# A change to a kernel

A Trainium2 kernel in raw Bass. Each change is traced through the code before it is run; then its result is given, and at the end why.

## The inputs

From the reference program:

~~~python
D_MODEL = 1024
BATCH = 1
SEQ = 1024
DEPTH = 2
GRID_W = 64
CTX_LEN = 256
EPS = 1e-6
NEG_INF = -1e30
HEAD_DIM = 64
N_Q_HEADS = (D_MODEL // 2) // HEAD_DIM
N_KV_HEADS = N_Q_HEADS // 4
Q_GROUP = N_Q_HEADS // N_KV_HEADS
WINDOW = 128
BLOCK = 128
ROPE_BASE = 10000.0
ATT_WIDTH = N_Q_HEADS * HEAD_DIM
KV_WIDTH = N_KV_HEADS * HEAD_DIM
GM_WIDTH = D_MODEL // 2
GM_GROUPS = 8
GM_GROUP_DIM = GM_WIDTH // GM_GROUPS
CHUNK = 128
Q_END = ATT_WIDTH
KV_END = Q_END + 2 * KV_WIDTH
IN_WIDTH = KV_END + 2 * GM_WIDTH
MIX_WIDTH = ATT_WIDTH + GM_WIDTH
POOL_SIZES = (2, 4, 8, 16)
POOL_GROUPS = len(POOL_SIZES)
POOL_GROUP_DIM = D_MODEL // POOL_GROUPS
D_FF_DENSE = 256 * ((8 * D_MODEL // 3 + 255) // 256)
N_EXPERTS = 8
TOP_K = 2
D_FF_EXPERT = 7 * D_MODEL // 2
N_EVEN = (DEPTH + 1) // 2
N_ODD = DEPTH // 2
kernel_name = "hybrid_window_gmlp_pool_moe_dit"
_drawn_inputs = setup_inputs
def setup_inputs(seed: int = 0) -> dict:
    key = jax.random.key(seed)
    ks = jax.random.split(key, 24)
    D = D_MODEL
    f32 = jnp.float32
    nrm = lambda k, shp, s: jax.random.normal(k, shp, f32) * s
    return {
        "x": nrm(ks[0], (BATCH, SEQ, D), 1.0),
        "c": nrm(ks[1], (BATCH, D), 1.0),
        "ctx": nrm(ks[2], (BATCH, CTX_LEN, D), 1.0),
        "c_ctx": nrm(ks[3], (D,), 1.0),
        "w_ada": nrm(ks[4], (DEPTH, D, 6 * D), D ** -0.5),
        "b_ada": nrm(ks[5], (DEPTH, 6 * D), 0.02),
        "w_in": nrm(ks[6], (N_EVEN, D, IN_WIDTH), D ** -0.5),
        "attn_sink": nrm(ks[7], (N_EVEN, N_Q_HEADS), 1.0),
        "gm_gain": 1.0 + nrm(ks[8], (N_EVEN, GM_WIDTH), 0.1),
        "gm_w_s": nrm(ks[9], (N_EVEN, GM_GROUPS, CHUNK, CHUNK), CHUNK ** -0.5),
        "gm_b_s": 1.0 + nrm(ks[10], (N_EVEN, GM_GROUPS, CHUNK), 0.1),
        "w_out": nrm(ks[11], (N_EVEN, MIX_WIDTH, D), MIX_WIDTH ** -0.5),
        "ffn_w_gate": nrm(ks[12], (N_EVEN, D, D_FF_DENSE), D ** -0.5),
        "ffn_w_up": nrm(ks[13], (N_EVEN, D, D_FF_DENSE), D ** -0.5),
        "ffn_w_down": nrm(ks[14], (N_EVEN, D_FF_DENSE, D), D_FF_DENSE ** -0.5),
        "pool_w": nrm(ks[15], (N_ODD, POOL_GROUPS, POOL_GROUP_DIM, POOL_GROUP_DIM), POOL_GROUP_DIM ** -0.5),
        "pool_scale": 1.0 + nrm(ks[16], (N_ODD, D), 0.1),
        "router_w": nrm(ks[17], (N_ODD, D, N_EXPERTS), D ** -0.5),
        "moe_w_gate": nrm(ks[18], (N_ODD, N_EXPERTS, D, D_FF_EXPERT), D ** -0.5),
        "moe_w_up": nrm(ks[19], (N_ODD, N_EXPERTS, D, D_FF_EXPERT), D ** -0.5),
        "moe_w_down": nrm(ks[20], (N_ODD, N_EXPERTS, D_FF_EXPERT, D), D_FF_EXPERT ** -0.5),
        "final_gain": 1.0 + nrm(ks[21], (D,), 0.1),
    }
def setup_inputs(seed=0):
    import zlib
    import numpy as np
    out = dict(_drawn_inputs(seed))
    spreads = {}
    factors = {'attn_sink': 31.127}
    for name, (base, spread) in spreads.items():
        noise = np.random.default_rng([zlib.crc32(name.encode()), seed]).standard_normal(out[name].shape)
        drawn = base * np.exp(spread * noise) if base else spread * noise
        out[name] = __import__('jax').numpy.asarray(drawn.astype(out[name].dtype))
    for name, factor in factors.items():
        out[name] = (out[name] * factor).astype(out[name].dtype)
    return out
~~~

## The kernel

This version passes the check below. Parts that the changes do not touch are left out, as marked.

~~~python
from contextlib import ExitStack
import numpy as np
import concourse.bass as bass
from concourse import mybir
P = 128
D = 1024
SEQ = 1024
CTX_LEN = 256
DEPTH = 2
GRID_W = 64
EPS = 1e-6
NEG_INF = -1e30
HEAD = 64
Q_HEADS = D // 2 // HEAD
# ... lines 15 to 17 left out
GM_GROUPS = 8
WINDOW = 128
POOL_SIZES = (2, 4, 8, 16)
# ... lines 21 to 23 left out
N_EXPERTS = 8
TOP_K = 2
# ... lines 26 to 31 stand in the diff
CHUNK_FF = 256
FB = CHUNK_FF // P
TOKENS = 512
TILES_PASS = TOKENS // P
# ... lines 36 to 77 left out
    def sem(name):
        used.append(nc.alloc_semaphore(f"{phase}_{name}"))
        return used[-1]
    ctx.callback(clear)
    return sem
def modulation_phase(nc, mod, dram, keep, first_load):
    F, R = mybir.dt.float32, mybir.dt.float32r
    ACT, ALU = mybir.ActivationFunctionType, mybir.AluOpType
    ctx = ExitStack()
    with ctx:
        def sb(n, s, d=F):
            return ctx.enter_context(nc.sbuf_tensor(f"mod_{n}", s, d))
# ... lines 90 to 94 left out
        sem = phase_semaphores(nc, ctx, "mod")
# ... lines 96 to 105 left out
        eps = sb("eps", [P, 1])
        root = sb("root", [P, TX + TC])
        rstd = sb("rstd", [P, TX + TC])
# ... lines 109 to 141 left out
        def _(pe):
# ... lines 143 to 152 left out
            def columns(n):
# ... lines 154 to 180 left out
        def _(act):
# ... lines 182 to 184 left out
            for g, (first, tiles, _) in enumerate(GROUPS):
# ... lines 186 to 191 left out
                act.activation(root[:, first:first + tiles], sums[:, first:first + tiles], ACT.Sqrt, scale=1.0 / D,
                               bias=eps[:, 0:1]).then_inc(rooted, 1)
# ... lines 194 to 253 left out
def projection_phase(nc, w_in, w_ada, dram, keep):
    F, R = mybir.dt.float32, mybir.dt.float32r
    ACT, ALU = mybir.ActivationFunctionType, mybir.AluOpType
    ctx = ExitStack()
    with ctx:
        def sb(n, s, d=F):
            return ctx.enter_context(nc.sbuf_tensor(f"proj_{n}", s, d))
# ... lines 261 to 265 left out
        sem = phase_semaphores(nc, ctx, "proj")
        W = 256
        w_hi = [sb(f"w_hi{i}", [P, KD, W], R) for i in range(2)]
        def in_place(n, s):
            raw = nc.alloc_sbuf_tensor_at(f"proj_raw_{n}", s, F, offset=nc.sbuf_base)
            return sb(n, s, R), raw
# ... lines 272 to 285 left out
        summed, pick_ok, vec_mm, vec_out = (sem(n) for n in ("summed", "pick_ok", "vec_mm", "vec_out"))
# ... lines 287 to 496 left out
def attention_phase(nc, sink, w_ada, dram, keep):
    F, R = mybir.dt.float32, mybir.dt.float32r
    ACT, ALU, AX = mybir.ActivationFunctionType, mybir.AluOpType, mybir.AxisListType
    ctx = ExitStack()
    with ctx:
        def sb(n, s, d=F):
            return ctx.enter_context(nc.sbuf_tensor(f"att_{n}", s, d))
        def ps(n, s):
            return ctx.enter_context(nc.psum_tensor(f"att_{n}_ps", s, F))
        sem = phase_semaphores(nc, ctx, "att")
        CTX = TC * P
        GROUP = Q_HEADS // (KV_WIDTH // HEAD)
# ... lines 509 to 548 left out
        def _(pe):
            def score(s):
                n, h = STEPS[s]
                first, last, at = band(n)
                side = h // GROUP
# ... lines 554 to 577 left out
            def value(g, quarter):
                n, h = STEPS[g * GROUP]
                first, last, _ = band(n)
                side = h // (Q_HEADS // 2)
# ... lines 582 to 655 left out
        def _(act):
# ... lines 657 to 669 left out
            def copy_turned(s):
# ... lines 671 to 676 left out
                act.activation(prob_t[g % 2][:, 0:keys // P, h, :],
                               turn_ps[:, FAR:FAR + keys].rearrange("p (a q) -> p a q", q=P), ACT.Copy).then_inc(copied, 1)
# ... lines 679 to 685 left out
        def _(pool):
            for s, (n, h) in enumerate(STEPS):
                first, last, _ = band(n)
# ... lines 689 to 695 stand in the diff
    with ctx:
        def sb(n, s, d=F):
            return ctx.enter_context(nc.sbuf_tensor(f"mix_{n}", s, d))
        def ps(n, s):
            bank = ctx.enter_context(nc.psum_tensor(f"mix_{n}_ps", [P, 512], F))
# ... lines 701 to 703 left out
        sem = phase_semaphores(nc, ctx, "mix")
        GM = D // 2
        KB = 2
        BLOCKS = KD // KB
# ... lines 708 to 728 stand in the diff
        vec_ps, col_ps, gate_ps = y_ps[0], y_ps[2][:, 0:4 * VEC_ROWS].rearrange("p (j r) -> p j r", r=VEC_ROWS), (y_ps[3], y_ps[1])
        w_s_ld, gain_ld, vec_ld, bias_ld, x_ld = sem("w_s_ld"), sem("gain_ld"), sem("vec_ld"), sem("bias_ld"), [sem(f"x_ld{i}") for i in range(2)]
        w_ld, w_rounded, w_split = [sem(f"w_ld{b}") for b in range(BLOCKS)], sem("w_rounded"), sem("w_split")
        made, vec_mm, vec_ok, col_mm, gate_mm, gate_ok, mod_st = (
            sem(n) for n in ("made", "vec_mm", "vec_ok", "col_mm", "gate_mm", "gate_ok", "mod_st"))
        w_turned, w_copied, summed, rooted, rstd_ok, v_ok, mixed, gm_ok = (
            sem(n) for n in ("w_turned", "w_copied", "summed", "rooted", "rstd_ok", "v_ok", "mixed", "gm_ok"))
# ... lines 736 to 746 stand in the diff
        def _(sp):
            sp.dma_start(w_s[:, :, :], gm["w_s"].rearrange("a g t s -> t (a g) s")).then_inc(w_s_ld, 16)
            sp.dma_start(gain[:, :], gm["gain"][0, :].partition_broadcast(P)).then_inc(gain_ld, 16)
            blocks = gm["w_out"].rearrange("a (k p) f -> p (a k) f", p=P)
            for b in range(BLOCKS):
                k = slice(b * KB, (b + 1) * KB)
                sp.dma_start(w_raw[:, k, :], blocks[:, k, :]).then_inc(w_ld[b], 16)
                if b == 0:
                    at = 0
                    for layer, vectors in ((0, range(2, 6)), (1, range(6))):
                        rows = b_ada[layer, vectors[0] * D:(vectors[-1] + 1) * D].rearrange("(r d) -> r d", d=512)
# ... lines 758 to 773 stand in the diff
            pool.memset(first[:, :, :], 0.0).then_inc(made, 1)
            pool.wait_ge(made, 1)
            pool.memset(first[0:1, 0, :], 1.0)
# ... lines 777 to 789 stand in the diff
                for half in range(2):
                    row = 2 * i + half
                    pe.matmul(vec_ps[0:VEC_ROWS, :], keep["pick"][:, VEC_ROWS - 1 - row:2 * VEC_ROWS - 1 - row],
                              keep["mod_sum"][:, i - PROJ_VECTORS, half * 512:(half + 1) * 512],
                              start=(row == 2 * PROJ_VECTORS), stop=False)
            pe.matmul(vec_ps[0:VEC_ROWS, :], keep["ident"][0:VEC_ROWS, 0:VEC_ROWS], keep["vec_part"][:, :], start=False, stop=True)\
              .then_inc(vec_mm, 1)
# ... lines 797 to 803 left out
            for g in range(GM_GROUPS):
                if g >= 2:
                    pe.wait_ge(gm_ok, g - 1)
                pe.matmul(gm_ps[g % 2][:, :, :], w_s_t[:, g, :], keep["v_gm"][:, :, g * HEAD:(g + 1) * HEAD],
                          start=True, stop=True).then_inc(mixed, 1)
# ... lines 809 to 816 left out
            def turn(t):
                if t == 0:
                    pe.wait_ge(gm_ok, GM_GROUPS)
                if t >= 2:
                    pe.wait_ge(cat_split, 2 * (t - 1))
# ... lines 822 to 827 stand in the diff
                    pe.wait_ge(w_split, BLOCKS)
                    pe.wait_ge(gate_ok, 3)
# ... lines 830 to 835 stand in the diff
                        pe.matmul(bank[:, :], cat_hi[t % 2][:, k, :], w_hi[:, k, cols], start=(k == 0), stop=False)
                        pe.matmul(bank[:, :], cat_hi[t % 2][:, k, :], w_lo[:, k, cols], start=False, stop=False)
# ... lines 838 to 845 left out
        def _(act):
            act.wait_ge(summed, 2)
            act.activation(root[:, :], v_sum[:, :], ACT.Sqrt, scale=1.0 / GM, bias=eps[:, 0:1]).then_inc(rooted, 1)
            def round_w(b):
                k = slice(b * KB, (b + 1) * KB)
# ... lines 851 to 856 stand in the diff
            for b in range(1, BLOCKS):
                round_w(b)
            def round_cat(t):
                for half in range(2):
# ... lines 861 to 864 left out
                    act.activation(cat_hi[t % 2][:, 4 * half:4 * half + 4, :], by_feature(t, half), ACT.Copy)\
# ... lines 866 to 884 stand in the diff
            dve.memset(eps[:, :], EPS).then_inc(summed, 1)
            dve.tensor_tensor(v_sum[:, :], keep["v_sums"][:, :, 0], keep["v_sums"][:, :, 1], ALU.add).then_inc(summed, 1)
            dve.wait_ge(rooted, 1)
            dve.reciprocal(rstd[:, :], root[:, :]).then_inc(rstd_ok, 1)
# ... lines 889 to 891 left out
                dve.scalar_tensor_tensor(keep["v_gm"][:, t, :], keep["v_gm"][:, t, :], rstd[:, t:t + 1], gain[:, :],
                                         ALU.mult, ALU.mult).then_inc(v_ok, 1)
            def rest_w(b):
                k = slice(b * KB, (b + 1) * KB)
                dve.wait_ge(w_rounded, b + 1)
                dve.tensor_tensor(w_lo[:, k, :], w_raw[:, k, :], w_hi[:, k, :].bitcast(F), ALU.subtract).then_inc(w_split, 1)
            def vectors():
                dve.wait_ge(vec_mm, 1)
                dve.tensor_tensor(vec[:, :], vec_ps[0:VEC_ROWS, :], vec_bias[:, :], ALU.add).then_inc(vec_ok, 1)
# ... lines 901 to 937 left out
            for i, (layer, vector) in enumerate(REST_VECTORS):
                if vector >= 3:
                    cols = keep["ffn_cols"] if layer == 0 else keep["moe_cols"]
# ... lines 941 to 943 left out
            x.then_inc(gate_ok, 1)
# ... lines 945 to 953 stand in the diff
    F, R = mybir.dt.float32, mybir.dt.float32r
    ACT, ALU = mybir.ActivationFunctionType, mybir.AluOpType
    ctx = ExitStack()
    with ctx:
        def sb(n, s, d=F):
            return ctx.enter_context(nc.sbuf_tensor(f"pool_{n}", s, d))
# ... lines 960 to 964 left out
        sem = phase_semaphores(nc, ctx, "pool")
# ... lines 966 to 968 left out
        band, edge, weights, x_norm = (keep[n] for n in ("pool_band", "pool_edge", "pool_weights", "xn_rows"))
        shift, scale, gate, scales = (sb(n, [P, D]) for n in ("shift", "scale", "gate", "scales"))
# ... lines 971 to 979 left out
        gated = sb("gated", [P, D])
        sums, root, rstd = (sb(n, [P, 2 * TX]) for n in ("sums", "root", "rstd"))
        eps = sb("eps", [P, 1])
# ... lines 983 to 986 left out
        mod_ld, out_ld, x_st = (sem(n) for n in ("mod_ld", "out_ld", "x_st"))
# ... lines 988 to 1168 left out
def routing_phase(nc, router_w, dram, keep):
    F, I = mybir.dt.float32, mybir.dt.int32
    ACT, ALU, AX = mybir.ActivationFunctionType, mybir.AluOpType, mybir.AxisListType
    ctx = ExitStack()
    with ctx:
        def sb(n, s, d=F):
            return ctx.enter_context(nc.sbuf_tensor(f"route_{n}", s, d))
# ... lines 1176 to 1180 left out
        sem = phase_semaphores(nc, ctx, "route")
        E = N_EXPERTS
        router = sb("router", [P, KD, E])
        before = sb("before", [P, P])
        ones = sb("ones", [P, P])
        expert_of = sb("expert_of", [P, E])
# ... lines 1187 to 1282 left out
        def _(act):
            for i in range(2 * KD):
                k = i % KD
                act.wait_ge(turned, i + 1)
                act.activation(h[i][:, :], turn_ps[i % 3][:, :], ACT.Identity, scale=keep["moe_cols"][:, 0, k:k + 1],
                               bias=keep["moe_cols"][:, 1, k:k + 1]).then_inc(h_ok, 1)
# ... lines 1289 to 1387 left out
            dve.tensor_copy(keep["table"][:, :, :], table_f[0:1, :, :])
# ... lines 1389 to 1392 left out
def output_phase(nc, final_gain, dram, keep, out):
    F, I = mybir.dt.float32, mybir.dt.int32
    ACT, ALU = mybir.ActivationFunctionType, mybir.AluOpType
    ctx = ExitStack()
    with ctx:
        def sb(n, s, d=F):
            return ctx.enter_context(nc.sbuf_tensor(f"out_{n}", s, d))
        sem = phase_semaphores(nc, ctx, "out")
        EARLY = keep["out_early"].shape[1]
        N = TX + TILES_PASS
# ... lines 1403 to 1405 left out
        sums, root, rstd = (sb(n, [P, N]) for n in ("sums", "root", "rstd"))
        eps, warm = sb("eps", [P, 1]), sb("warm", [P, 1])
        ld, eps_ok, squared, rooted, ready, done = (sem(n) for n in ("ld", "eps_ok", "squared", "rooted", "ready", "done"))
        x_ld = keep["early_ld"] + [sem(f"x_ld{t}") for t in range(EARLY, TX)]
        stored, summed, written = sem("stored"), sem("summed"), sem("written")
# ... lines 1411 to 1440 left out
        def _(act):
            act.wait_ge(eps_ok, 1)
            act.activation(warm[:, :], eps[:, :], ACT.Sqrt)
            for t in range(N):
# ... lines 1445 to 1449 left out
                act.activation(root[:, t:t + 1], sums[:, t:t + 1], ACT.Sqrt, scale=1.0 / D, bias=eps[:, 0:1]).then_inc(rooted, 1)
        @block.vector
        def _(dve):
            dve.memset(eps[:, :], EPS).then_inc(eps_ok, 1)
            dve.wait_ge(ld, 16)
            for t in range(N):
                dve.wait_ge(rooted, t + 1)
# ... lines 1457 to 1463 stand in the diff
    gate_w, up_w, down_w = weights
    ctx = ExitStack()
    with ctx:
        def sb(n, s, d=F):
            return ctx.enter_context(nc.sbuf_tensor(f"{name}_{n}", s, d))
        def ps(n):
            return ctx.enter_context(nc.psum_tensor(f"{name}_{n}", [P, TOKENS], F))
        def in_place(n, s):
# ... lines 1472 to 1487 stand in the diff
        y_t = sb("y_t", [P, KD, TOKENS])
        if y_out is None:
            y_out = sb("y_out", [P, TILES_PASS, D])
# ... lines 1491 to 1494 left out
        g_loaded, u_loaded, d_loaded = ([sem(f"{n}_ld{i}") for i in range(2)] for n in "gud")
        x_loaded, all_stored = (sem(n) for n in ("x_ld", "all_st"))
        aside_ld = sem("aside_ld") if aside else None
# ... lines 1498 to 1500 left out
        x_turned, x_rounded, x_whole, x_split = (sem(n) for n in ("x_t", "x_rnd", "x_wh", "x_spl"))
# ... lines 1502 to 1507 stand in the diff
            return table is not None and width == P
        S0 = 0 if table is None else 16
        FETCHED = 0 if table is None else 1
        def wait_stored(eng, p, t):
            if table is not None or p:
                eng.wait_ge(y_stored[t], p * 16 + S0)
        weighed = sem("weighed") if table is not None else None
        scattered = sem("scattered") if table is not None else None
# ... lines 1516 to 1585 left out
        def _(sp):
            def pick(w, expert, lo_row, rows, lo_col, cols):
# ... lines 1588 to 1590 left out
            def load_in(p, c, par, expert):
                n = p * C + c
                sp.wait_ge(u_done, (n - 1) * FB + U0)
                sp.dma_start(raw_g[par][:, :, :], pick(gate_w, expert, 0, D, c * CHUNK_FF, CHUNK_FF)
                             .rearrange("(k p) f -> p k f", p=P)).then_inc(g_loaded[par], 16)
                sp.dma_start(raw_u[par][:, :, :], pick(up_w, expert, 0, D, c * CHUNK_FF, CHUNK_FF)
                             .rearrange("(k p) f -> p k f", p=P)).then_inc(u_loaded[par], 16)
# ... lines 1598 to 1601 left out
            def expert_of(p):
                if table is None:
                    return 0
                return sp.value_load(table[0:1, 0, bass.ds(p, 1)], min_val=0, max_val=gate_w.shape[0] - 1)
            def one_pass(p):
                expert = expert_of(p)
                def step(c, par):
                    load_in(p, c, par, expert)
                    load_down(p, c - 1, 1 - par, expert)
                chunk_pairs(sp, p, 1, C - 1, step)
# ... lines 1612 to 1618 stand in the diff
            pool.sem_inc(x_turned, X0)
            def fetch(p):
                pool.wait_ge(x_turned, p * KD + X0)
                for t in range(TILES_PASS):
                    rows_of(pool, p, t, x_rows[:, t, :]).then_inc(x_loaded, 16)
            def add_result(p):
                for t in range(TILES_PASS):
# ... lines 1626 to 1628 left out
                    pool.dma_start(y_rows(p, t), y_out[:, t, :], accum_op=ALU.add).then_inc(done[t], 16)
# ... lines 1630 to 1663 left out
            if table is not None:
                fetch(0)
                pool.memset(y_out[:, :, :], 0.0).then_inc(scattered, 1)
                pool.wait_ge(scattered, 1)
# ... lines 1668 to 1673 stand in the diff
                    follows = pool.value_load(table[0:1, 1, bass.ds(p + 1, 1)], min_val=0, max_val=len(WIDTHS))
                    with pool.If(follows > 0):
# ... lines 1676 to 1678 left out
            if aside:
                pool.wait_ge(aside_ld, 16 * len(aside))
        @block.tensor
        def _(pe):
            pe.sem_inc(u_done, U0)
            pe.sem_inc(y_done, Y0)
            def turn_rows(p, k):
                if k == 0:
                    if table is not None or p:
                        pe.wait_ge(x_loaded, (p + FETCHED) * TILES_PASS * 16)
                    pe.wait_ge(silu_done, p * C * FB + H0)
                    pe.wait_ge(h_whole, p * C * FB + H0)
                if k >= 4:
                    pe.wait_ge(x_whole, p * KD + k - 3)
                for t in range(TILES_PASS):
                    last = pe.transpose(x_ps[k % 4][:, t * P:(t + 1) * P], x_rows[:, t, k * P:(k + 1) * P],
                                        ident[:, :])
                last.then_inc(x_turned, 1)
# ... lines 1697 to 1753 left out
            def hidden_few(p, c, par):
                n = p * C + c
                early = type(c) is int and c < 2
# ... lines 1757 to 1798 left out
            def pass_of_few(p):
# ... lines 1800 to 1809 left out
                pe.sem_inc(y_turned, KD)
                return leaving
            def one_pass(p, width, narrow):
# ... lines 1813 to 1818 left out
                chunk_pairs(pe, p, 1, C - 1, step)
                leaving = pe.mark_branch_hint_location() if table is not None else None
# ... lines 1821 to 1828 stand in the diff
            act.sem_inc(silu_done, H0)
            act.sem_inc(y_left, O0)
            def round_up(n, par, raw, hi, loaded, rounded, freed, count):
                act.wait_ge(freed, count)
                act.wait_ge(loaded[par], (n - par) * 8 + 16)
                act.activation(hi[par][:, :, :], raw[par][:, :, :], ACT.Copy).then_inc(rounded, 1)
# ... lines 1835 to 1858 left out
            def ready_tokens(p):
                act.wait_ge(u_done, p * C * FB + U0)
                act.wait_ge(h_split, p * C * FB + H0)
                for k in range(KD):
                    act.wait_ge(x_turned, p * KD + k + 1 + X0)
                    act.wait_ge(x_split, p * KD + k - 1 + 2)
                    act.activation(x_full[:, k % 2, :], x_ps[k % 4][:, :], ACT.Identity,
                                   scale=columns[:, 0, k:k + 1], bias=columns[:, 1, k:k + 1]).then_inc(x_whole, 1)
                    act.wait_ge(x_whole, p * KD + k + 1)
                    act.activation(x[:, k, 0, :], x_full[:, k % 2, :], ACT.Copy).then_inc(x_rounded, 1)
# ... lines 1869 to 1894 left out
            def one_pass(p, width, narrow):
# ... lines 1896 to 1915 left out
                for t in range(TILES_PASS):
                    if t < tiles:
                        act.wait_ge(y_turned, p * KD + 2 * t + 1 + T0)
                        wait_stored(act, p, t)
                        if table is not None:
                            act.wait_ge(weighed, p + 1)
                        act.activation(y_out[:, t, 0:D // 2], y_ps[2 * t % 4][:, :], ACT.Copy, scale=weight_at(t))\
# ... lines 1923 to 1929 stand in the diff
                ready_tokens(0)
            each_width(act, "act", one_pass)
            ran = passes if table is None else act.value_load(table[0:1, 0, 15:16], min_val=1, max_val=passes)
            for t in range(TILES_PASS):
                act.wait_ge(y_stored[t], ran * 16 + S0 - 16 if table is not None else (passes - 1) * 16)
            act.sem_inc(all_stored, 1)
        @block.vector
        def _(dve):
# ... lines 1938 to 1940 left out
            else:
                dve.sem_inc(y_added, A0)
            dve.sem_inc(g_split, W0)
            dve.sem_inc(u_split, W0)
# ... lines 1945 to 1995 left out
            def split_tokens(p, k):
                dve.wait_ge(x_rounded, p * KD + k + 1)
                dve.tensor_tensor(x[:, k, 1, :], x_full[:, k % 2, :], x[:, k, 0, :].bitcast(F),
                                  ALU.subtract).then_inc(x_split, 1)
            def whole_few(p, c, par):
                n = p * C + c
                dve.wait_ge(silu_done, (n + 1) * FB + H0)
                gated = h_full[:, par, 0:CHUNK_FF]
# ... lines 2004 to 2033 left out
            def one_pass(p, width, narrow):
# ... lines 2035 to 2039 left out
                def step(c, par, share=2, rest_next=True):
# ... lines 2041 to 2054 left out
                    else:
                        rest_hidden(p, c, par, 0, width)
# ... lines 2057 to 2062 stand in the diff
                    rest_hidden(p, c, par, 1, width)
                    if share:
# ... lines 2065 to 2083 left out
                else:
                    dve.wait_ge(y_added, (p + 1) * C * KD + A0)
                    dve.sem_inc(y_whole, 1)
                tiles = -(-width // P)
                for t in range(tiles):
                    dve.wait_ge(y_turned, p * KD + 2 * t + 2 + T0)
                    wait_stored(dve, p, t)
                    if table is not None:
                        dve.wait_ge(weighed, p + 1)
                    dve.tensor_scalar(y_out[:, t, D // 2:D], y_ps[(2 * t + 1) % 4][:, :], weight_at(t), None, ALU.mult)\
                       .then_inc(y_right, TILES_PASS - tiles + 1 if t == tiles - 1 else 1)
                return leaving
# ... lines 2096 to 2104 stand in the diff
def backbone(nc, a, tables, out):
    F, R, I = mybir.dt.float32, mybir.dt.float32r, mybir.dt.int32
    dram = dict(tables)
    for name, shape, dtype in (("pool_mod", [4, D], F), ("x2", [SEQ, D], F), ("x3", [SEQ + TOKENS, D], F),
                               ("xn", [SEQ + TOKENS, D], F)):
        dram[name] = nc.dram_tensor(f"scratch_{name}", shape, dtype).ap()
    outer = ExitStack()
    with outer:
        outer.enter_context(nc.allow_non_contiguous_dma(reason="small vectors and tables, one number to a partition"))
        def sb(stack, n, s, d=F):
            return stack.enter_context(nc.sbuf_tensor(n, s, d))
        keep = {
            "ident": sb(outer, "ident", [P, P]),
            "ffn_cols": sb(outer, "ffn_cols", [P, 3, KD]),
# ... lines 2119 to 2124 left out
            "token_now": sb(outer, "token_now", [P, TILES_PASS], I),
            "tokens": sb(outer, "tokens", [P, TX], I),
            "table": sb(outer, "table", [1, 2, MAX_PASSES_PAD], I),
        }
# ... lines 2129 to 2134 stand in the diff
            keep["c_silu"] = left.enter_context(nc.sbuf_tensor("c_silu", [P, 2, KD], F))
            with right:
                with tokens_side:
                    for name in ("x_hi", "x_lo"):
                        keep[name] = tokens_side.enter_context(nc.sbuf_tensor(name, [P, KD, SEQ + CTX_LEN], R))
                    keep["w_first_raw"] = nc.alloc_sbuf_tensor_at("w_first_raw", [P, KD, CHUNK_FF], F, offset=nc.sbuf_base)
                    keep["w_first_lo"] = tokens_side.enter_context(nc.sbuf_tensor("w_first_lo", [P, KD, CHUNK_FF], R))
                    keep["first_ld"] = outer.enter_context(nc.semaphore("first_ld"))
                    def first_load(sp):
# ... lines 2144 to 2151 stand in the diff
                        keep[f"{name}_at"] = nc.sbuf_top
                    projection_phase(nc, a["w_in"], a["w_ada"], dram, keep)
# ... lines 2154 to 2165 stand in the diff
            return pool.dma_start(to, dram["xn"][(p * TILES_PASS + t) * P:(p * TILES_PASS + t + 1) * P, :])
        groups = len(POOL_SIZES)
        pooling, wide = ExitStack(), D // groups
        with pooling:
            keep["dense_rows"] = sb(pooling, "dense_rows", [P, TILES_PASS, D])
            keep["dense_stored"] = [pooling.enter_context(nc.semaphore(f"dense_stored{t}")) for t in range(TILES_PASS)]
# ... lines 2172 to 2177 left out
            tables_aside = (
                (keep["pool_band"][:, :, :, :], dram["band"].rearrange("g e s t -> s g e t")),
                (keep["pool_edge"][:, :, :, :], dram["edge"].rearrange("g e s t -> s g e t")),
                (keep["pool_weights"][:, :, :, :], a["pool_w"].rearrange("a g (c p) d -> p (a g) c d", p=P)),
                *((dram["xn"][SEQ + i * P:SEQ + (i + 1) * P, :].rearrange("p (k q) -> p k q", q=P),
# ... lines 2183 to 2189 stand in the diff
            routing_phase(nc, a["router_w"], dram, keep)
        def slot_tile(pool, p, t, to):
# ... lines 2192 to 2194 left out
            pool.sem_inc(gathered, 1)
# ... lines 2196 to 2234 left out
        return nc.dram_tensor(name, a.shape, mybir.dt.from_np(a.dtype), kind="ExternalInput").ap()
    for name in _INS:
        aps[name] = declare(f"in_{name}", np.ascontiguousarray(inputs[name]))
    for name, table in constants().items():
# ... lines 2239 to 2243 left out
~~~

## The check

Each version is built for the chip and then run in the instruction-level simulator with its race detector on. The run must end, and the outputs must be finite and agree with the reference within bounds. A version can fail by a data race, a semaphore race, a deadlock, NaN or inf, wrong values, a read of memory that it has not written, or a refusal by the build. The simulator fills memory that was never written with NaN and refuses most reads of bytes that still belong to an earlier tile.

## Change 1, to the kernel above

~~~diff
--- before.py
+++ after.py
@@ -26,6 +26,7 @@
 REST_VECTORS = [(0, v) for v in range(2, 6)] + [(1, v) for v in range(6)]
 PROJ_VECTORS = 5
 VEC_ROWS = 2 * len(REST_VECTORS)
+FFN_X_FROM = 80 * 1024
 KD = D // P
 TX = SEQ // P
 TC = CTX_LEN // P
@@ -689,7 +690,7 @@
                 row = prob[s % PROBS][:, 0:last - first + CTX]
                 pool.wait_ge(inverse_ok, s + 1)
                 pool.tensor_scalar(row, row, inverse[s % 3][:, 0:1], None, ALU.mult).then_inc(scaled, 1)
-def mixer_output_phase(nc, b_ada, gm, dram, keep):
+def mixer_output_phase(nc, b_ada, gm, ffn_w, dram, keep):
     F, R = mybir.dt.float32, mybir.dt.float32r
     ACT, ALU = mybir.ActivationFunctionType, mybir.AluOpType
     ctx = ExitStack()
@@ -708,21 +709,24 @@
         w_hi = sb("w_hi", [P, KD, D], R)
         w_raw = nc.alloc_sbuf_tensor_at("mix_w_raw", [P, KD, D], F, offset=nc.sbuf_base)
         w_lo = sb("w_lo", [P, KD, D], R)
-        first = sb("first", [VEC_ROWS, 2, P])
+        first = ctx.enter_context(nc.sbuf_tensor("mix_first", [VEC_ROWS, 2, P], F, side="right"))
         vec_bias = sb("vec_bias", [VEC_ROWS, 512])
         vec = sb("vec", [VEC_ROWS, 512])
+        gated = nc.alloc_sbuf_tensor_at("mix_gated", [P, D], F, offset=nc.sbuf_base)
         w_s = sb("w_s", [P, GM_GROUPS, P])
-        w_s_t = sb("w_s_t", [P, GM_GROUPS, P])
-        bias = sb("bias", [P, GM_GROUPS])
+        w_s_t = nc.alloc_sbuf_tensor_at("mix_w_s_t", [P, GM_GROUPS, P], F, offset=keep["x_first_at"] + TILES_PASS * D * 4)
         gain = sb("gain", [P, GM])
-        eps = sb("eps", [P, 1])
-        v_sum, root, rstd = sb("v_sum", [P, TX]), sb("root", [P, TX]), sb("rstd", [P, TX])
+        bias, eps, v_sum, root, rstd, ssum, sroot, srstd = (
+            ctx.enter_context(nc.sbuf_tensor(f"mix_{n}", [P, w], F, side="right"))
+            for n, w in (("bias", GM_GROUPS), ("eps", 1), ("v_sum", TX), ("root", TX), ("rstd", TX), ("ssum", TX),
+                         ("sroot", TX), ("srstd", TX)))
         cat_hi = [sb(f"cat_hi{i}", [P, KD, P], R) for i in range(2)]
         cat_lo = [sb(f"cat_lo{i}", [P, KD, P], R) for i in range(2)]
-        gated = sb("gated", [P, D])
-        x_new = [sb(f"x_new{i}", [P, D]) for i in range(2)]
-        x_norm = [keep["x_first"][:, t, :] for t in range(TILES_PASS)] + [sb(f"x_norm{i}", [P, D])[:, :] for i in range(2)] * 2
-        ssum, sroot, srstd = (sb(n, [P, TX]) for n in ("ssum", "sroot", "srstd"))
+        x_new, x_late = ([nc.alloc_sbuf_tensor_at(f"mix_{n}{i}", [P, D], F, offset=keep["v_gm_at"] + (2 * j + i) * D * 4)
+                          for i in range(2)] for j, n in enumerate(("x_new", "x_norm")))
+        x_norm = [keep["x_first"][:, t, :] for t in range(TILES_PASS)] + [x_late[i][:, :] for i in range(2)] * 2
+        TOKENS_AT = {4: ((), (0,)), 5: ((1,), (2, 3)), 6: ((4, 5), (6, 7))}
+        ffn_x, ffn_x_raw, ffn_cols = keep["ffn_x"], keep["ffn_x_raw"], keep["ffn_cols"]
         gm_ps = [ps(f"gm{i}", [P, TX, HEAD]) for i in range(2)]
         turn_ps = [ps(f"turn{i}", [P, 4, P]) for i in range(2)]
         y_ps = [ps(f"y{i}", [P, 512]) for i in range(4)]
@@ -736,11 +740,14 @@
         turned, cat_rounded, cat_split, y_mm, y_read, x_ok, squared, s_root, s_rstd, x_normed = (
             sem(n) for n in ("turned", "cat_rounded", "cat_split", "y_mm", "y_read", "x_ok", "squared", "s_root",
                              "s_rstd", "x_normed"))
-        x_st = [sem(f"x_st{i}") for i in range(2)]
+        x_st = keep["x_st"]
+        tok_turned, tok_whole, tok_rounded, tok_split = (sem(n) for n in ("tok_turned", "tok_whole", "tok_rounded", "tok_split"))
+        tok_ps = [b.rearrange("p t h -> p (t h)") for b in gm_ps]
         def stores(t):
             return 16 * sum(1 if i < TILES_PASS else 2 for i in range(t % 2, t + 1, 2))
         def by_feature(t, half):
             return keep["att"][:, :, t * P:(t + 1) * P] if half == 0 else turn_ps[t % 2][:, :, :]
+        assert nc.sbuf_base <= keep["ffn_x_at"] and keep["ffn_x_at"] + KD * 2 * (TOKENS + CHUNK_FF) * 4 <= nc.sbuf_top
         block = ctx.enter_context(nc.Block())
         x_tiles = gm["x"].rearrange("a (t p) d -> (a t) p d", p=P)
         @block.sync
@@ -758,16 +765,27 @@
                         sp.dma_start(vec_bias[at:at + 2 * len(vectors), :], rows).then_inc(vec_ld, 16)
                         at += 2 * len(vectors)
                     sp.dma_start(bias[:, :], gm["b_s"].rearrange("a g t -> t (a g)")).then_inc(bias_ld, 16)
+            def store(t):
+                sp.wait_ge(x_normed, t + 1)
+                sp.dma_start(dram["x2"][t * P:(t + 1) * P, :], x_new[t % 2][:, :]).then_inc(x_st[t % 2], 16)
+                if t >= TILES_PASS:
+                    sp.dma_start(dram["xn"][t * P:(t + 1) * P, :], x_norm[t]).then_inc(x_st[t % 2], 16)
+            sp.wait_ge(mixed, GM_GROUPS)
             for t in range(TX):
                 if t >= 2:
+                    store(t - 2)
                     sp.wait_ge(x_st[t % 2], stores(t - 2))
-                    sp.wait_ge(x_normed, t - 1)
                 sp.dma_start(x_new[t % 2][:, :], x_tiles[t]).then_inc(x_ld[t % 2], 16)
                 if t == 1:
+                    for side, w in enumerate(ffn_w):
+                        sp.dma_start(keep["ffn_first_raw"][:, :, side, :],
+                                     w[0, 0:D, 0:CHUNK_FF].rearrange("(k p) f -> p k f", p=P)).then_inc(keep["ffn_first_ld"], 16)
                     sp.wait_ge(vec_ok, 1)
                     halves = dram["pool_mod"].rearrange("v (h d) -> (v h) d", h=2)
                     sp.dma_start(halves[0:6, :], vec[8:14, :]).then_inc(mod_st, 16)
                     sp.dma_start(halves[6:8, :], vec[18:20, :]).then_inc(mod_st, 16)
+            for t in range(TX - 2, TX):
+                store(t)
             sp.wait_ge(mod_st, 32)
         @block.gpsimd
         def _(pool):
@@ -777,13 +795,6 @@
             pool.memset(first[0:2, 1, :], 1.0).then_inc(made, 1)
             pool.wait_ge(made, 2)
             pool.memset(first[0:1, 1, :], 0.0).then_inc(made, 1)
-            for t in range(TX):
-                pool.wait_ge(x_normed, t + 1)
-                pool.dma_start(dram["x2"][t * P:(t + 1) * P, :], x_new[t % 2][:, :]).then_inc(x_st[t % 2], 16)
-                if t >= TILES_PASS:
-                    pool.dma_start(dram["xn"][t * P:(t + 1) * P, :], x_norm[t]).then_inc(x_st[t % 2], 16)
-            for i in range(2):
-                pool.wait_ge(x_st[i], stores(TX - 2 + i))
         @block.tensor
         def _(pe):
             for i in range(PROJ_VECTORS, len(REST_VECTORS)):
@@ -822,6 +833,15 @@
                 for j in range(4):
                     x = pe.transpose(turn_ps[t % 2][:, j, :], keep["u"][:, t, j * P:(j + 1) * P], keep["ident"][:, :])
                 x.then_inc(turned, 1)
+            def turn_tokens(k):
+                if k == 0:
+                    pe.wait_ge(x_normed, TILES_PASS)
+                if k >= 2:
+                    pe.wait_ge(tok_whole, k - 1)
+                for t in range(TILES_PASS):
+                    x = pe.transpose(tok_ps[k % 2][:, t * P:(t + 1) * P], keep["x_first"][:, t, k * P:(k + 1) * P],
+                                     keep["ident"][:, :])
+                x.then_inc(tok_turned, 1)
             def project(t):
                 pe.wait_ge(cat_split, 2 * t + 2)
                 if t == 0:
@@ -830,6 +850,9 @@
                 if t >= 2:
                     pe.wait_ge(y_read, t - 1)
                 for half in range(2):
+                    if t in TOKENS_AT:
+                        for k in TOKENS_AT[t][half]:
+                            turn_tokens(k)
                     bank = y_ps[2 * (t % 2) + half]
                     cols = slice(half * 512, (half + 1) * 512)
                     for k in range(KD):
@@ -851,6 +874,7 @@
                 act.wait_ge(w_ld[b], 16)
                 act.activation(w_hi[:, k, :], w_raw[:, k, :], ACT.Copy).then_inc(w_rounded, 1)
             round_w(0)
+            act.wait_ge(vec_mm, 1)
             for i in range(2):
                 act.wait_ge(w_turned, i + 1)
                 act.activation(w_s_t[:, 4 * i:4 * i + 4, :], turn_ps[i][:, :, :], ACT.Copy).then_inc(w_copied, 1)
@@ -866,19 +890,28 @@
                        .then_inc(cat_rounded, 1)
             def norm(t):
                 act.wait_ge(x_ok, t + 1)
-                if t < TILES_PASS:
-                    act.wait_ge(vec_mm, 1)
-                elif t >= TILES_PASS + 2:
+                if t >= TILES_PASS + 2:
                     act.wait_ge(x_st[t % 2], stores(t - 2))
                 act.activation(x_norm[t], x_new[t % 2][:, :], ACT.Square, accum_out=ssum[:, t:t + 1]).then_inc(squared, 1)
                 act.wait_ge(squared, t + 1)
                 act.activation(sroot[:, t:t + 1], ssum[:, t:t + 1], ACT.Sqrt, scale=1.0 / D, bias=eps[:, 0:1]).then_inc(s_root, 1)
                 act.wait_ge(s_rstd, t + 1)
                 act.activation(x_norm[t], x_new[t % 2][:, :], ACT.Copy, scale=srstd[:, t:t + 1]).then_inc(x_normed, 1)
+            def ready_tokens(k):
+                if k == 0:
+                    act.wait_ge(gate_ok, 1)
+                act.wait_ge(tok_turned, k + 1)
+                act.activation(ffn_x_raw[:, k, 1, :], tok_ps[k % 2][:, :], ACT.Identity, scale=ffn_cols[:, 0, k:k + 1],
+                               bias=ffn_cols[:, 1, k:k + 1]).then_inc(tok_whole, 1)
+                act.wait_ge(tok_whole, k + 1)
+                act.activation(ffn_x[:, k, 0, :], ffn_x_raw[:, k, 1, :], ACT.Copy).then_inc(tok_rounded, 1)
             round_cat(0)
             for t in range(TX):
                 if t + 1 < TX:
                     round_cat(t + 1)
+                for ks in TOKENS_AT.get(t, ()):
+                    for k in ks:
+                        ready_tokens(k)
                 norm(t)
         @block.vector
         def _(dve):
@@ -945,9 +978,16 @@
             for half in range(2):
                 dve.wait_ge(gate_mm, half + 1)
                 dve.tensor_copy(keep["gate0"][:, half * 512:(half + 1) * 512], gate_ps[half][:, :]).then_inc(gate_ok, 1)
+            def split_tokens(k):
+                dve.wait_ge(tok_rounded, k + 1)
+                dve.tensor_tensor(ffn_x[:, k, 1, :], ffn_x_raw[:, k, 1, :], ffn_x[:, k, 0, :].bitcast(F), ALU.subtract)\
+                   .then_inc(tok_split, 1)
             for t in range(TX):
                 if t + 1 < TX:
                     rest_cat(t + 1)
+                for ks in TOKENS_AT.get(t, ()):
+                    for k in ks:
+                        split_tokens(k)
                 add(t)
                 norm(t)
 def pool_phase(nc, pool_scale, ident, dram, keep):
@@ -1457,7 +1497,7 @@
                 dve.reciprocal(rstd[:, t:t + 1], root[:, t:t + 1]).then_inc(ready, 1)
                 dve.wait_ge(ready, t + 1)
                 dve.scalar_tensor_tensor(x[t], x[t], rstd[:, t:t + 1], gain[:, :], ALU.mult, ALU.mult).then_inc(done, 1)
-def expert_mlp_phase(nc, name, shape, weights, columns, ident, rows_of, y_rows, table, aside=None, gate_row=None, results=None, y_out=None, last_stored=None, x_rows=None):
+def expert_mlp_phase(nc, name, shape, weights, columns, ident, rows_of, y_rows, table, aside=None, gate_row=None, results=None, y_out=None, last_stored=None, x_rows=None, early=None):
     F, R = mybir.dt.float32, mybir.dt.float32r
     ACT, ALU, AX = mybir.ActivationFunctionType, mybir.AluOpType, mybir.AxisListType
     passes, C = shape
@@ -1472,16 +1512,19 @@
             raw = nc.alloc_sbuf_tensor_at(f"{name}_raw_{n}", s, F, offset=nc.sbuf_base)
             return sb(n, s, R), raw
         sem = phase_semaphores(nc, ctx, name)
+        if x_rows is None:
+            x_rows = sb("x_rows", [P, TILES_PASS, D])
         gu_hi = [sb(f"gu_hi{i}", [P, KD, 2, CHUNK_FF], R) for i in range(2)]
-        gu_lo, raw_gu = zip(*(in_place(f"gu_lo{i}", [P, KD, 2, CHUNK_FF]) for i in range(2)))
+        second = in_place("gu_lo1", [P, KD, 2, CHUNK_FF])
+        d_hi = [sb(f"d_hi{i}", [P, FB, D], R) for i in range(2)]
+        d_lo, raw_d = zip(*(in_place(f"d_lo{i}", [P, FB, D]) for i in range(2)))
+        if early is not None:
+            assert nc.sbuf_base == early["ffn_x_at"], (nc.sbuf_base, early["ffn_x_at"])
+        x = sb("x", [P, KD, 2, TOKENS], R)
+        gu_lo, raw_gu = zip(in_place("gu_lo0", [P, KD, 2, CHUNK_FF]), second)
         g_hi, u_hi = ([w[:, :, side, :] for w in gu_hi] for side in range(2))
         g_lo, u_lo = ([w[:, :, side, :] for w in gu_lo] for side in range(2))
         raw_g, raw_u = ([w[:, :, side, :] for w in raw_gu] for side in range(2))
-        d_hi = [sb(f"d_hi{i}", [P, FB, D], R) for i in range(2)]
-        d_lo, raw_d = zip(*(in_place(f"d_lo{i}", [P, FB, D]) for i in range(2)))
-        if x_rows is None:
-            x_rows = sb("x_rows", [P, TILES_PASS, D])
-        x = sb("x", [P, KD, 2, TOKENS], R)
         h_full = sb("h_full", [P, FB, TOKENS])
         x_full = h_full
         h = [sb(f"h{i}", [P, FB, 2, TOKENS], R) for i in range(2)]
@@ -1502,6 +1545,7 @@
         g_done, u_done, silu_done, h_whole, h_rounded, h_split = (sem(n) for n in ("g_mm", "u_mm", "silu", "h_wh", "h_rnd", "h_spl"))
         halves_added, y_whole = sem("halves"), sem("y_wh")
         y_done, y_added, y_turned, y_left, y_right = (sem(n) for n in ("y_mm", "y_add", "y_t2", "y_l", "y_r"))
+        X_STORED = 16 * (TX - TILES_PASS + TILES_PASS // 2) if early is not None else 0
         gate_loaded = sem("gate_ld") if table is not None else None
         gate_all = y_t[:, 0:2, :].rearrange("p a b -> p (a b)")
         def few(width):
@@ -1612,7 +1656,12 @@
                 if has_next(p):
                     load_in(p + 1, 0, parity(p + 1, 0), expert_of(p + 1))
                 load_down(p, C - 1, parity(p, C - 1), expert)
-            load_in(0, 0, 0, expert_of(0))
+            if early is None:
+                load_in(0, 0, 0, expert_of(0))
+            else:
+                sp.wait_ge(early["ffn_first_ld"], 32)
+                sp.sem_inc(g_loaded[0], 16)
+                sp.sem_inc(u_loaded[0], 16)
             each_pass(sp, one_pass)
         @block.gpsimd
         def _(pool):
@@ -1668,6 +1717,8 @@
                 for t, rows in enumerate(results.spare_rows):
                     pool.dma_start(rows, y_out[:, t, :]).then_inc(y_stored[t], 16)
             if table is None:
+                for stored in early["x_st"]:
+                    pool.wait_ge(stored, X_STORED)
                 each_pass(pool, one_pass)
             else:
                 with pool.Fori(0, passes - 1) as p:
@@ -1821,8 +1872,11 @@
                 down(p, C - 1, parity(p, C - 1), width, narrow, has_next(p))
                 turn_result(p, width, narrow)
                 return leaving
-            for k in range(KD):
-                turn_rows(0, k)
+            if early is None:
+                for k in range(KD):
+                    turn_rows(0, k)
+            else:
+                pe.sem_inc(x_turned, KD)
             each_width(pe, "pe", one_pass)
         @block.scalar
         def _(act):
@@ -1923,7 +1977,8 @@
                            .then_inc(y_left, TILES_PASS - tiles + 1 if t == tiles - 1 else 1)
                 return leaving
             if table is None:
-                ready_tokens(0)
+                act.sem_inc(x_whole, KD)
+                act.sem_inc(x_rounded, KD)
             round_g(0, 0, 0)
             round_u(0, 0, 0)
             if table is not None:
@@ -2057,6 +2112,9 @@
                     whole(p, c, 1, width, narrow)
                     if share == 1:
                         dve.wait_ge(y_turned, p * KD + T0)
+                        if early is not None and p == 0:
+                            for stored in early["x_st"]:
+                                dve.wait_ge(stored, X_STORED)
                     if share:
                         for db in range(2):
                             add(p, c - 1, db, cols, share == 1)
@@ -2096,9 +2154,11 @@
             if table is not None:
                 rest_g(0, 0, 0)
                 rest_u(0, 0, 0)
-            for k in range(KD):
-                split_tokens(0, k)
-            if table is None:
+            if table is not None:
+                for k in range(KD):
+                    split_tokens(0, k)
+            else:
+                dve.sem_inc(x_split, KD)
                 rest_g(0, 0, 0)
                 rest_u(0, 0, 0)
             each_width(dve, "dve", one_pass)
@@ -2129,6 +2189,8 @@
         picked = outer.enter_context(nc.semaphore("picked"))
         gathered = outer.enter_context(nc.semaphore("gathered"))
         named = outer.enter_context(nc.semaphore("named"))
+        keep["x_st"] = [outer.enter_context(nc.semaphore(f"x_st{i}")) for i in range(2)]
+        keep["ffn_first_ld"] = outer.enter_context(nc.semaphore("ffn_first_ld"))
         right, right_short, left, tokens_side = ExitStack(), ExitStack(), ExitStack(), ExitStack()
         with left:
             keep["attn_cols"] = left.enter_context(nc.sbuf_tensor("attn_cols", [P, 4, KD], F))
@@ -2144,8 +2206,10 @@
                         piece = a["w_in"].rearrange("a (k p) f -> p (a k) f", p=P)[:, :, KV_END:KV_END + CHUNK_FF]
                         sp.dma_start(keep["w_first_raw"][:, :, :], piece).then_inc(keep["first_ld"], 16)
                     modulation_phase(nc, a, dram, keep, first_load)
-                    for name, shape in (("pick", [P, 2 * VEC_ROWS - 1]), ("vec_part", [VEC_ROWS, 512]), ("u", [P, TX, D // 2]), ("v_gm", [P, TX, D // 2]), ("v_sums", [P, TX, 2])):
+                    for name, shape in (("v_gm", [P, TX, D // 2]), ("u", [P, TX, D // 2]), ("v_sums", [P, TX, 2]),
+                                        ("pick", [P, 2 * VEC_ROWS - 1]), ("vec_part", [VEC_ROWS, 512])):
                         keep[name] = right.enter_context(nc.sbuf_tensor(name, shape, F, side="right"))
+                        keep[f"{name}_at"] = nc.sbuf_top
                     for name, shape, dtype in (("q_parts", [P, Q_HEADS, SEQ], R), ("k_parts", [P, 4, SEQ + CTX_LEN], R),
                                                ("v", [P, TX + TC, KV_WIDTH], F)):
                         keep[name] = right_short.enter_context(nc.sbuf_tensor(name, shape, dtype, side="right"))
@@ -2154,12 +2218,19 @@
                 keep["gate0"] = left.enter_context(nc.sbuf_tensor("gate0", [P, D], F))
                 keep["att"] = left.enter_context(nc.sbuf_tensor("att", [P, Q_HEADS // 2, SEQ], F))
                 x_first_at = nc.sbuf_base
+                keep["x_first_at"] = x_first_at
                 keep["x_first"] = nc.alloc_sbuf_tensor_at("x_first", [P, TILES_PASS, D], F, offset=x_first_at)
+                pool_tables = len(POOL_SIZES) * (3 * P + D // len(POOL_SIZES) // P * (D // len(POOL_SIZES))) * 4
+                keep["ffn_x_at"] = x_first_at + TILES_PASS * D * 4 + pool_tables + FFN_X_FROM
+                keep["ffn_x"] = nc.alloc_sbuf_tensor_at("ffn_x_early", [P, KD, 2, TOKENS], R, offset=keep["ffn_x_at"])
+                keep["ffn_x_raw"] = nc.alloc_sbuf_tensor_at("ffn_x_raw", [P, KD, 2, TOKENS], F, offset=keep["ffn_x_at"])
+                keep["ffn_first_raw"] = nc.alloc_sbuf_tensor_at("ffn_first_raw", [P, KD, 2, CHUNK_FF], F,
+                                                                offset=keep["ffn_x_at"] + KD * 2 * TOKENS * 4)
                 with nc.sbuf_tensor("mod_sum", [P, len(REST_VECTORS) - PROJ_VECTORS, D], F) as keep["mod_sum"]:
                     with right_short:
                         attention_phase(nc, a["attn_sink"], a["w_ada"], dram, keep)
                     mixer_output_phase(nc, a["b_ada"], {"x": a["x"], "w_s": a["gm_w_s"], "b_s": a["gm_b_s"], "gain": a["gm_gain"],
-                                                        "w_out": a["w_out"]}, dram, keep)
+                                                        "w_out": a["w_out"]}, (a["ffn_w_gate"], a["ffn_w_up"]), dram, keep)
         def tile_rows(y):
             return lambda p, t: y[bass.ds((p * TILES_PASS + t) * P, P), :]
         def token_tile(pool, p, t, to):
@@ -2183,7 +2254,7 @@
                    keep["ident"][:, :].unsqueeze(1).to_broadcast([P, KD, P])) for i in range(TILES_PASS)))
             expert_mlp_phase(nc, "ffn", (SEQ // TOKENS, FF_DENSE // CHUNK_FF), (a["ffn_w_gate"], a["ffn_w_up"], a["ffn_w_down"]),
                              keep["ffn_cols"], keep["ident"], token_tile, tile_rows(dram["x2"]), None, tables_aside,
-                             y_out=keep["dense_rows"], last_stored=keep["dense_stored"], x_rows=keep["x_first"])
+                             y_out=keep["dense_rows"], last_stored=keep["dense_stored"], x_rows=keep["x_first"], early=keep)
             keep["pool_h_hi"] = nc.alloc_sbuf_tensor_at("pool_h_hi", [P, TX, D], R, offset=nc.sbuf_base)
             keep["xn_rows"] = sb(pooling, "xn_rows", [P, TX, D])
             pool_phase(nc, a["pool_scale"], keep["ident"], dram, keep)
~~~

### Trace

1. Hunks in order:
- `FFN_X_FROM` = 81920 bytes.
- The mixer takes `ffn_w`. `first` and the small vectors move to the right side, `gated` lies over `w_s`, `w_s_t` over the tail of `mod_sum`, and `x_new`/`x_late` over `v_gm`.
- New `tok_*` semaphores; `tok_ps` views `gm_ps`; an assert is added.
- SP takes the stores from the pool queue, and also loads `ffn_first_raw`.
- PE gains `turn_tokens`, ACT `ready_tokens` and an earlier `vec_mm` wait, DVE `split_tokens`.
- The expert phase reorders its buffers and takes `early`. SP replaces the first `load_in`, and PE, ACT and DVE the pass-0 token work, by `sem_inc`; pool and DVE wait on `x_st`.
- `backbone` adds outer semaphores, reorders the right side, and places the early tensors.

2. Does `w_s_t` destroy live data? `mod_sum` is [P, 5, 1024] fp32, 20480 bytes at `x_first_at`. `w_s_t` starts at +16384 and is 4096 bytes, exactly vector 4 of `mod_sum`. Its readers are the matmuls ending in `.then_inc(vec_mm, 1)`. ACT now runs `act.wait_ge(vec_mm, 1)` before copying into `w_s_t`. Those matmuls wait on nothing from this copy. `x_first` covers bytes 0 to 16383, and its first writer, `norm(0)`, is later on ACT. The removed wait in `norm` is covered.

3. Does `gated` collide with `w_s`? Both are 4096 bytes. PE transposes `w_s` early. The products that feed `gated` come from `project`, later on PE, and the Trainium skill's TensorE page says matmuls start and complete in program order. DVE writes `gated` after seeing those products. This closes.

4. `x_new` and `x_late` over `v_gm`: `v_gm` is 8*512*4 = 16384 bytes, four 4096-byte tiles. It is the first right-side allocation, and `keep[f"{name}_at"] = nc.sbuf_top` is read directly after it. The last readers are the group matmuls counted by `mixed`; `sp.wait_ge(mixed, GM_GROUPS)` precedes the first `x_new` load. `x_late` is first written by `norm(4)`, after `x_ok`, hence after a load. Nothing before `mixed` needs x tiles, so the wait closes no cycle.

5. Stores. At t = 2, SP runs `store(0)` (waits `x_normed` 1), waits `x_st[0]` for 16, then reloads slot 0. At t = 6, `store(4)` adds two increments and the wait is stores(4) = 16*(1+1+2) = 64. At the end `store(6)` and `store(7)` bring each semaphore to 96. ACT at t = 6 waits 64 before rewriting `x_late[0]`, which only the full set of earlier stores can give, because `store(6)` needs that very `norm`. `X_STORED` = 16*(4+2) = 96 agrees.

6. Space in the mixer. From `x_first_at`: `mod_sum` 20480, `w_hi` 32768, `w_lo` 32768, `vec_bias` and `vec` 4096, `w_s` 4096, `gain` 2048, `cat_hi` and `cat_lo` 16384; sum 112640. `ffn_x_at` is +16384, plus 4*(384+512)*4 = 14336, plus 81920 = 112640. The assert `nc.sbuf_base <= keep["ffn_x_at"]` holds with equality. The early area takes 16*768*4 = 49152, ending at +161792. The right side holds 32768 + 64 + 160 + 2048 + 1024 + 8*32 = 36320 with padding to 32 bytes, so the assert needs +198112 under the top.

7. Space in the dense phase. Before `x`: `gu_hi` 32768, `gu_lo1` 16384, `d_hi` 16384, `d_lo` 16384 = 81920, equal to `FFN_X_FROM`. The assert on `ffn_x_at` then asks for a phase base of +30720. The lines that set that base are left out; 16384 for `x_first` plus 14336 for tables fits that base. From there `x` 32768, `gu_lo0` 16384, `h_full` 4096, `h` 16384, `y_t` 16384 end at +198656. These are the former buffers reordered, so their total has not grown. If it fits, the 198112 of step 6 fits too. `ffn_first_raw` at +32768 from `ffn_x_at` is exactly `gu_lo0`, with the same shape and strides.

8. Can the dense phase overwrite `x_new` while unawaited stores still read it? `v_gm` is the top 16384 bytes. `h` ends at +182272 and `y_t` is the next 16384 to +198656, so only `y_t` can reach that area. The first write to `y_t` is the add under `share == 1`; ahead of it DVE waits each `x_st` for `X_STORED` at p = 0. The DRAM side: the pool queue waits the same before `each_pass`, so its fetch of `xn` rows 512 on and its accumulation into `x2` follow the stores.

9. Token turning on PE, trip by trip. `project(4)`: half 1 turns k = 0 after `x_normed` 4. Those four norms need tiles 0 to 3, already projected. `project(5)`: half 0 turns k = 1; half 1 turns k = 2 (wait `tok_whole` 1) and 3 (wait 2). `tok_whole` 2 comes from ACT's `ready_tokens(1)` at t = 5, after `round_cat(6)`, which needs `turn(6)`. Is `turn(6)` before `project(5)` on PE? That loop is left out. `turn(t)` waits only `cat_split` 2*(t-1), tiles up to t-2, which fits turning one tile ahead, as ACT and DVE also run ahead with `round_cat(t + 1)` and `rest_cat(t + 1)`. With that order there is no cycle; the printed lines show none.

10. `project(6)`: k = 4, 5 wait `tok_whole` 3, 4, given at ACT's t = 5; k = 6, 7 wait 5, 6, given by `ready_tokens(4)` and `(5)` at t = 6 after `round_cat(7)`. DVE at t = 6 does `rest_cat(7)`, splits 4 to 7, then `add(6)`. Splits wait only on ACT, and `ready_tokens` waits for no `add(6)`. All eight splits precede `add(6)`.

11. PSUM. `tok_ps` reuses the `gm_ps` banks, 8*64 = 512 fp32. Their DVE readers finish before `pe.wait_ge(gm_ok, GM_GROUPS)` in `turn(0)`. Bank k%2 is rewritten after `tok_whole` k-1, thus after the read of k-2. Transposes stand before the `y_ps` group of a half and use other banks, so no open group loses its bits under the PSUM page's first-matmul rule.

12. Values. ACT writes whole tokens to `ffn_x_raw[:, k, 1, :]`, waits `tok_whole`, and writes the rounded part at index 0. DVE subtracts in place at index 1 after `tok_rounded`. This is the layout of `x[:, k, 0]` and `x[:, k, 1]`. Scale and bias are the columns the dense phase used; `gate_ok` ≥ 1 follows the column writes, and the later `gate_ok` increments come from the same engine.

13. Handover. SP waits `ffn_first_ld` for 32, both loads, then gives `g_loaded[0]` and `u_loaded[0]` 16 each. The next increment on parity 0 is chunk 2, whose load waits for `u_done` of chunk 0, hence after ACT used 16. `x_turned`, `x_whole`, `x_rounded` and `x_split` each gain KD = 8, the same totals as eight steps. For p = 1, `fetch` waits 8 + X0, `turn_rows` waits `x_loaded` 64, and `split_tokens` waits `x_rounded` 8+k+1: unchanged. With a table, `split_tokens` still follows `rest_u`. `zip(in_place(...), second)` yields the pair order intended.

14. Weighing. No fault is found. The riskiest new access is the first `y_t` write over possibly unfinished `x_new` reads, closed by `dve.wait_ge(stored, X_STORED)`. What remains open is the unseen PE loop order and the unseen base before the exact assert; both fit the printed numbers. The forecast is a pass.

Verdict before the run: it passes the check (chance of passing: 82 in 100).

### Result

The version read memory that it had not written, or went out of bounds.

~~~text
RuntimeError: Attempt to read data for sbuf tensor ffn_raw_gu_lo0_6204 (id: 139) accessed memory that's potentially conflicting with
  - ffn_first_raw_2933 (line 2227, 
~~~

## Trying a fix

The message names the tensor being read, `ffn_raw_gu_lo0`, and the owner of its bytes, `ffn_first_raw`; it is cut after "line 2227". In the mixer SP loads chunk 0 through `keep["ffn_first_raw"]`. In the dense phase `load_in(0, 0, 0, ...)` is replaced by `sem_inc`, so `round_g` and `round_u` read through `raw_gu[0]`, a new tensor at the same address that nothing has written. Equal addresses do not pass ownership to a new tensor. The same slip stands at `x`: the mixer writes `ffn_x_early`, while the matmuls would likely read the new `ffn_x`. A repair must read through the handles that were written, as `x_rows` already does with `x_first`. Rebinding both names once keeps the space reserved and covers every later reader and writer.

~~~diff
--- before.py
+++ after.py
@@ -1523,4 +1523,6 @@
         x = sb("x", [P, KD, 2, TOKENS], R)
         gu_lo, raw_gu = zip(in_place("gu_lo0", [P, KD, 2, CHUNK_FF]), second)
+        if early is not None:
+            x, raw_gu = early["ffn_x"], (early["ffn_first_raw"], raw_gu[1])
         g_hi, u_hi = ([w[:, :, side, :] for w in gu_hi] for side in range(2))
         g_lo, u_lo = ([w[:, :, side, :] for w in gu_lo] for side in range(2))
~~~

Both handovers then use the tensor that holds the data, with the shapes, dtypes and addresses of the ones replaced. The allocations remain, so no space total or semaphore count moves, and the address assert was already satisfied in this build. Later chunks write and read `raw_gu[0]` through one handle, and `gu_lo[0]` still takes its bytes in place. The risk is a second fault further into the dense phase, such as the first `y_t` write; a pass is likely. Chance of passing: 84 in 100.

The patched version passed the check.

The run confirms that the refusal is gone and that no second fault hid behind it; it was not run on a chip. The patch quiets the check: the rebound names have the addresses, shapes and dtypes of those they replace, so the program does the same as before. It gives up no overlap and no part of the change. That `x` needed the rebinding is not proven, since no run tested that half alone. The bodies of `round_g` and `round_u` and the matmuls that read `x` are left out; for the weights the message names the tensor that was read, for `x` the reader is inferred.

## Why change 1 failed

The deciding rule is in the statement of the check: the simulator "refuses most reads of bytes that still belong to an earlier tile", and an equal address does not hand the bytes over. Before the change, `load_in(0, 0, 0, expert_of(0))` and `ready_tokens(0)` wrote under the phase's own names ahead of the first reads. By the code's addresses and the wait for both loads, a chip would read the intended data; only the checker objects (not run on a chip).

The trace in hindsight. Step 7 was the wrong turn: "`ffn_first_raw` at +32768 from `ffn_x_at` is exactly `gu_lo0`, with the same shape and strides." The arithmetic is right, but equal address was taken as enough, without asking which tensor object the read names. Step 12 did the same for the tokens: "This is the layout of `x[:, k, 0]` and `x[:, k, 1]`", while the writer is `ffn_x_early` and the reader the phase's own `x`; whether that read would be refused as well was not run alone. Step 13 counted only semaphores at the handover, although the `sem_inc` lines there replace the writes under the readers' names.

The printed code showed it. `x_rows=keep["x_first"]` hands over the tensor itself, whereas the phase took only `ffn_x_at`, `ffn_first_ld` and `x_st` from `early`. The patched version takes the two tensors as well. Step 14 ranked the `y_t` write as riskiest, and the patched version passed with that write unchanged. Its list of what remains open left out the one question that decided the run: under which tensor each handed-over byte is read.

To carry over. When a change moves a load or a computation into an earlier phase and leaves the result in place at a fixed offset, check that the later phase reads through the tensor that was written, since this simulator refuses most reads of those bytes through a new tensor that has not itself been written, even at the same address.
